# Sample-retention path: query scaling read from PSUM, the score product moved within its bank, and two Vector-engine steps rescheduled

A Trainium2 kernel in raw Bass, reviewed for correctness before it was run.

## The reference

~~~python
import math
import jax, jax.numpy as jnp
from jax import lax
import numpy as np
D_MODEL = 1024
BATCH = 1
SEQ = 1024
DEPTH = 1
DEC_BATCH = 8
DEC_SEQ = 8
PAST_LEN = 512
PAGE_SIZE = 128
DIFF_HEADS = 8
DIFF_HEAD_DIM = 64
DIFF_V_DIM = 2 * DIFF_HEAD_DIM
ROT_DIM = DIFF_HEAD_DIM // 4
ROPE_THETA = 500000.0
Q_BLOCK = 128
RET_HEADS = 4
RET_KEY_DIM = 256
RET_VALUE_DIM = 512
RET_THETA = 10000.0
RET_CHUNK = 128
FFN_HIDDEN = ((8 * D_MODEL // 3 + 255) // 256) * 256
NORM_EPS = 1e-5
NEG_INF = -1e30
DIFF_QK_W = DIFF_HEADS * 2 * DIFF_HEAD_DIM
DIFF_V_W = DIFF_HEADS * DIFF_V_DIM
RET_QK_W = RET_HEADS * RET_KEY_DIM
RET_V_W = RET_HEADS * RET_VALUE_DIM
IN_WIDTHS = (DIFF_QK_W, DIFF_QK_W, DIFF_V_W, RET_QK_W, RET_QK_W, RET_V_W, RET_V_W, D_MODEL, D_MODEL)
IN_W = sum(IN_WIDTHS)
kernel_name = "hybrid_diffattn_retention_decode_step"
F32 = jnp.float32
def rms_norm(x, g):
    xf = x.astype(F32)
    y = xf * lax.rsqrt(jnp.mean(xf * xf, axis=-1, keepdims=True) + NORM_EPS)
    return (y * g.astype(F32)).astype(x.dtype)
def rms_plain(xf):
    return xf * lax.rsqrt(jnp.mean(xf * xf, axis=-1, keepdims=True) + NORM_EPS)
def partial_rope(x, pos):
    half = ROT_DIM // 2
    freqs = jnp.exp(-math.log(ROPE_THETA) * jnp.arange(half, dtype=F32) * (2.0 / ROT_DIM))
    ang = pos[:, None] * freqs[None, :]
    cos = jnp.cos(ang)[None, :, None, None, :]
    sin = jnp.sin(ang)[None, :, None, None, :]
    xf = x.astype(F32)
    x1 = xf[..., :half]
    x2 = xf[..., half:ROT_DIM]
    out = jnp.concatenate([x1 * cos - x2 * sin, x2 * cos + x1 * sin, xf[..., ROT_DIM:]], axis=-1)
    return out.astype(x.dtype)
def ret_rotate(x, pos):
    half = RET_KEY_DIM // 2
    angle = jnp.exp(-math.log(RET_THETA) * jnp.linspace(0.0, 1.0, half, dtype=F32))
    ang = pos[:, None] * angle[None, :]
    cos = jnp.cos(ang)[None, :, None, :]
    sin = jnp.sin(ang)[None, :, None, :]
    xf = x.astype(F32).reshape(x.shape[:-1] + (half, 2))
    xe, xo = xf[..., 0], xf[..., 1]
    out = jnp.stack([xe * cos - xo * sin, xo * cos + xe * sin], axis=-1).reshape(x.shape)
    return out.astype(x.dtype)
def project_in(xn, w_in, pos):
    B, T = xn.shape[:2]
    splits = [int(s) for s in np.cumsum(IN_WIDTHS)[:-1]]
    qa, ka, va, qr, kr, vr, gr, gate_a, gate_b = jnp.split(xn @ w_in, splits, axis=-1)
    qa = partial_rope(qa.reshape(B, T, DIFF_HEADS, 2, DIFF_HEAD_DIM), pos)
    ka = partial_rope(ka.reshape(B, T, DIFF_HEADS, 2, DIFF_HEAD_DIM), pos)
    va = va.reshape(B, T, DIFF_HEADS, DIFF_V_DIM)
    qr = ret_rotate(qr.reshape(B, T, RET_HEADS, RET_KEY_DIM), pos)
    kr = ret_rotate(kr.reshape(B, T, RET_HEADS, RET_KEY_DIM), pos) * (RET_KEY_DIM ** -0.5)
    vr = vr.reshape(B, T, RET_HEADS, RET_VALUE_DIM)
    return qa, ka, va, qr, kr, vr, gr, gate_a, gate_b
def diff_scores(q, k, v, mask, lam):
    s = jnp.einsum('bqhcd,bkhcd->bhcqk', q, k).astype(F32) * (DIFF_HEAD_DIM ** -0.5)
    s = jnp.where(mask[None, None, None], s, NEG_INF)
    p = jax.nn.softmax(s, axis=-1)
    w = p[:, :, 0] - lam * p[:, :, 1]
    return jnp.einsum('bhqk,bkhe->bqhe', w.astype(v.dtype), v)
def diff_attn_prompt(q, k, v, lam):
    B, T = q.shape[:2]
    nb = T // Q_BLOCK
    qb = q.reshape(B, nb, Q_BLOCK, DIFF_HEADS, 2, DIFF_HEAD_DIM).swapaxes(0, 1)
    kpos = jnp.arange(T)
    def one_block(args):
        qi, bi = args
        qpos = bi * Q_BLOCK + jnp.arange(Q_BLOCK)
        return diff_scores(qi, k, v, qpos[:, None] >= kpos[None, :], lam)
    ob = lax.map(one_block, (qb, jnp.arange(nb)))
    return ob.swapaxes(0, 1).reshape(B, T, DIFF_HEADS, DIFF_V_DIM)
def diff_attn_sample(q, k_new, v_new, k_cache, v_cache, page_table, lam):
    DB, T = q.shape[:2]
    k_past = k_cache[page_table].reshape(DB, -1, DIFF_HEADS, 2, DIFF_HEAD_DIM)
    v_past = v_cache[page_table].reshape(DB, -1, DIFF_HEADS, DIFF_V_DIM)
    P = k_past.shape[1]
    k_all = jnp.concatenate([k_past, k_new], axis=1)
    v_all = jnp.concatenate([v_past, v_new], axis=1)
    mask = jnp.concatenate([jnp.ones((T, P), bool), jnp.tril(jnp.ones((T, T), bool))], axis=1)
    return diff_scores(q, k_all, v_all, mask, lam)
def ret_chunk(S, q, k, v, log_gamma):
    C = q.shape[1]
    idx = jnp.arange(C, dtype=F32)
    rel = idx[:, None] - idx[None, :]
    decay = jnp.where(rel >= 0, jnp.exp(log_gamma[:, None, None] * jnp.maximum(rel, 0.0)), 0.0)
    qk = jnp.einsum('bihd,bjhd->bhij', q, k) * decay[None]
    o = jnp.einsum('bhij,bjhe->bihe', qk, v)
    q_dec = jnp.exp((idx[:, None] + 1.0) * log_gamma[None, :])
    o = o + jnp.einsum('bihd,bhde->bihe', q * q_dec[None, :, :, None], S)
    k_dec = jnp.exp((C - 1.0 - idx)[:, None] * log_gamma[None, :])
    S_new = jnp.exp(C * log_gamma)[None, :, None, None] * S + jnp.einsum('bjhd,bjhe->bhde', k * k_dec[None, :, :, None], v)
    return S_new, o
def retention_prompt(q, k, v, log_gamma):
    B, T = q.shape[:2]
    nc = T // RET_CHUNK
    def chunks(x):
        return x.astype(F32).reshape((B, nc, RET_CHUNK) + x.shape[2:]).swapaxes(0, 1)
    S0 = jnp.zeros((B, RET_HEADS, RET_KEY_DIM, RET_VALUE_DIM), F32)
    S, o = lax.scan(lambda S, c: ret_chunk(S, c[0], c[1], c[2], log_gamma), S0, (chunks(q), chunks(k), chunks(v)))
    return S, o.swapaxes(0, 1).reshape(B, T, RET_HEADS, RET_VALUE_DIM)
def merge_out(oa, orr, gr, gate_a, gate_b, b_gate, subln_g, lam_init, w_pa, w_pb, w_o):
    B, T = oa.shape[:2]
    dtype = gr.dtype
    a = (rms_plain(oa.astype(F32)) * subln_g.astype(F32) * (1.0 - lam_init)).reshape(B, T, DIFF_V_W).astype(dtype)
    r = rms_plain(orr.astype(F32)).reshape(B, T, RET_V_W).astype(dtype) * jax.nn.silu(gr)
    ba, bb = jnp.split(b_gate, 2)
    m = jax.nn.sigmoid(gate_a + ba) * (a @ w_pa) + jax.nn.sigmoid(gate_b + bb) * (r @ w_pb)
    return m @ w_o
def swiglu(x, w_gu, w_down):
    g, u = jnp.split(x @ w_gu, 2, axis=-1)
    return (jax.nn.silu(g) * u) @ w_down
def setup_inputs(seed: int = 0) -> dict:
    key = jax.random.key(seed)
    ks = jax.random.split(key, 24)
    n_pages = PAST_LEN // PAGE_SIZE
    n_used = DEC_BATCH * n_pages
    n_phys = n_used + n_used // 4
    page_table = jax.random.permutation(ks[0], n_phys)[:n_used].reshape(DEC_BATCH, n_pages).astype(jnp.int32)
    def nrm(k, shape, scale):
        return scale * jax.random.normal(k, shape, F32)
    return {
        "x_prompt": nrm(ks[1], (BATCH, SEQ, D_MODEL), 1.0),
        "x_sample": nrm(ks[2], (DEC_BATCH, DEC_SEQ, D_MODEL), 1.0),
        "cache_k": nrm(ks[3], (DEPTH, n_phys, PAGE_SIZE, DIFF_HEADS, 2, DIFF_HEAD_DIM), 1.0),
        "cache_v": nrm(ks[4], (DEPTH, n_phys, PAGE_SIZE, DIFF_HEADS, DIFF_V_DIM), 1.0),
        "state_ret": nrm(ks[5], (DEPTH, DEC_BATCH, RET_HEADS, RET_KEY_DIM, RET_VALUE_DIM), 0.5),
        "page_table": page_table,
        "norm_mix_g": 1.0 + nrm(ks[6], (DEPTH, D_MODEL), 0.02),
        "w_in": nrm(ks[7], (DEPTH, D_MODEL, IN_W), D_MODEL ** -0.5),
        "b_gate": nrm(ks[8], (DEPTH, 2 * D_MODEL), 0.02),
        "lambda_q1": nrm(ks[9], (DEPTH, DIFF_HEAD_DIM), 0.1),
        "lambda_k1": nrm(ks[10], (DEPTH, DIFF_HEAD_DIM), 0.1),
        "lambda_q2": nrm(ks[11], (DEPTH, DIFF_HEAD_DIM), 0.1),
        "lambda_k2": nrm(ks[12], (DEPTH, DIFF_HEAD_DIM), 0.1),
        "subln_g": 1.0 + nrm(ks[13], (DEPTH, DIFF_V_DIM), 0.02),
        "w_pa": nrm(ks[14], (DEPTH, DIFF_V_W, D_MODEL), DIFF_V_W ** -0.5),
        "w_pb": nrm(ks[15], (DEPTH, RET_V_W, D_MODEL), RET_V_W ** -0.5),
        "w_o": nrm(ks[16], (DEPTH, D_MODEL, D_MODEL), D_MODEL ** -0.5),
        "norm_ffn_g": 1.0 + nrm(ks[17], (DEPTH, D_MODEL), 0.02),
        "w_gu": nrm(ks[18], (DEPTH, D_MODEL, 2 * FFN_HIDDEN), D_MODEL ** -0.5),
        "w_down": nrm(ks[19], (DEPTH, FFN_HIDDEN, D_MODEL), FFN_HIDDEN ** -0.5),
        "norm_final_g": 1.0 + nrm(ks[20], (D_MODEL,), 0.02),
    }
def reference(x_prompt, x_sample, cache_k, cache_v, state_ret, page_table,
              norm_mix_g, w_in, b_gate, lambda_q1, lambda_k1, lambda_q2, lambda_k2,
              subln_g, w_pa, w_pb, w_o, norm_ffn_g, w_gu, w_down, norm_final_g):
    T_p = x_prompt.shape[1]
    T_s = x_sample.shape[1]
    past = page_table.shape[1] * cache_k.shape[2]
    pos_p = jnp.arange(T_p, dtype=F32)
    pos_s = jnp.arange(T_s, dtype=F32) + past
    log_gamma = jnp.log(1.0 - jnp.exp2(-5.0 - jnp.arange(RET_HEADS, dtype=F32)))
    hp, hs = x_prompt, x_sample
    kp_l, vp_l, sp_l, ks_l, vs_l, ss_l = [], [], [], [], [], []
    for l in range(DEPTH):
        lam_init = 0.8 - 0.6 * math.exp(-0.3 * l)
        lam = (jnp.exp(jnp.sum(lambda_q1[l].astype(F32) * lambda_k1[l].astype(F32)))
               - jnp.exp(jnp.sum(lambda_q2[l].astype(F32) * lambda_k2[l].astype(F32))) + lam_init)
        xn = rms_norm(hp, norm_mix_g[l])
        qa, ka, va, qr, kr, vr, gr, g_a, g_b = project_in(xn, w_in[l], pos_p)
        oa = diff_attn_prompt(qa, ka, va, lam)
        s_p, orr = retention_prompt(qr, kr, vr, log_gamma)
        hp = hp + merge_out(oa, orr, gr, g_a, g_b, b_gate[l], subln_g[l], lam_init, w_pa[l], w_pb[l], w_o[l])
        hp = hp + swiglu(rms_norm(hp, norm_ffn_g[l]), w_gu[l], w_down[l])
        kp_l.append(ka)
        vp_l.append(va)
        sp_l.append(s_p.astype(x_prompt.dtype))
        xn = rms_norm(hs, norm_mix_g[l])
        qa, ka, va, qr, kr, vr, gr, g_a, g_b = project_in(xn, w_in[l], pos_s)
        oa = diff_attn_sample(qa, ka, va, cache_k[l], cache_v[l], page_table, lam)
        s_s, orr = ret_chunk(state_ret[l].astype(F32), qr.astype(F32), kr.astype(F32), vr.astype(F32), log_gamma)
        hs = hs + merge_out(oa, orr, gr, g_a, g_b, b_gate[l], subln_g[l], lam_init, w_pa[l], w_pb[l], w_o[l])
        hs = hs + swiglu(rms_norm(hs, norm_ffn_g[l]), w_gu[l], w_down[l])
        ks_l.append(ka)
        vs_l.append(va)
        ss_l.append(s_s.astype(state_ret.dtype))
    y_prompt = rms_norm(hp, norm_final_g)
    y_sample = rms_norm(hs, norm_final_g)
    return (y_prompt, y_sample, jnp.stack(kp_l), jnp.stack(vp_l), jnp.stack(sp_l),
            jnp.stack(ks_l), jnp.stack(vs_l), jnp.stack(ss_l))
_drawn_inputs = setup_inputs
def setup_inputs(seed=0):
    import zlib
    import numpy as np
    out = dict(_drawn_inputs(seed))
    spreads = {}
    factors = {'b_gate': 8.0,
     'lambda_q1': 8.0,
     'lambda_k1': 8.0,
     'subln_g': 6.538,
     'norm_ffn_g': 4.284,
     'norm_final_g': 2.957}
    for name, (base, spread) in spreads.items():
        noise = np.random.default_rng([zlib.crc32(name.encode()), seed]).standard_normal(out[name].shape)
        drawn = base * np.exp(spread * noise) if base else spread * noise
        out[name] = __import__('jax').numpy.asarray(drawn.astype(out[name].dtype))
    for name, factor in factors.items():
        out[name] = (out[name] * factor).astype(out[name].dtype)
    return out
~~~

## The kernel before

This version passed the check below.

Parts that the change does not touch are left out, as marked.

~~~python
import math
from contextlib import ExitStack
import numpy as np
import concourse.bass as bass
from concourse import mybir
F = mybir.dt.float32
R = mybir.dt.float32r
I32 = mybir.dt.int32
BF = mybir.dt.bfloat16
ALU = mybir.AluOpType
ACT = mybir.ActivationFunctionType
AX = mybir.AxisListType
D = 1024
TP = 1024
DB, DS = 8, 8
TS = DB * DS
T = TP + TS
NT = TP // 128 + 1
SAMPLE = NT - 1
KD = D // 128
PAST, PAGE = 512, 128
NPG = PAST // PAGE
N_PHYS = 40
DH, DHD, DV = 8, 64, 128
RH, RK, RV = 4, 256, 512
CH = 128
NC = TP // CH
FFN = 2816
NEG = -1e30
EPS = 1e-5
LAM_INIT = 0.8 - 0.6 * math.exp(-0.3 * 0)
WN = 512
N_TM = 14
N_FM = 8
N_GU = FFN // 256
DOWN_K = [8, 8, 6]
CHUNKS = [(0, 384), (384, 384), (768, 320)]
RING = 6
QA, KA, VA, QR, KR, VR = 0, 1024, 2048, 3072, 4096, 5120
PW = N_TM * WN
G_R, G_A, G_B = 0, 2048, 3072
W_TM, W_FM = 0, N_TM
W_PA = W_FM + N_FM
W_PB = W_PA + 2
W_O = W_PB + 4
W_GU = W_O + 2
W_DN = W_GU + N_GU
N_W = W_DN + 2 * len(DOWN_K)
W_NK = [KD] * W_DN + [k for k in DOWN_K for _ in range(2)]
PAIRS = FFN // 128
HT, HC = T // 2, T // 4
SLOTS = KD
FRONT = 3
OPERANDS = {True: ("A11", "A12", "A21", "A22"), False: ("A11", "S2", "A12", "S3", "S1", "A22", "S4")}
V_STEPS = {True: ("g", "h"), False: ("u2", "c11", "g", "u3", "c22", "u4", "c21", "h1", "c12", "g2", "h")}
S_STEPS = {True: ("sig",), False: ("p1", "sig", "sig2")}
V_LAST = ("g0", "h0", "g1", "h1", "g", "h")
S_LAST = ("sig0", "sig1", "sig")
# ... lines 59 to 74 left out
N_OPERANDS = operand(PAIRS)
DN_PART = [(0, 2), (2, 3), (3, NT)]
LAST_ORDER = [*range(NT - 4), SAMPLE, *range(NT - 4, NT - 1)]
def dn_place(w, t):
    return banks_before(w) + (LAST_ORDER.index(t) if w == N_W - 1 else t)
BY_DVE = [5, 6, 7]
PIECES = 2 * KD - len(BY_DVE) - 4
# ... lines 82 to 112 left out
def hybrid_layer(nc, x_prompt, x_sample, cache_k, cache_v, state_ret, page_table, norm_mix_g, w_in, b_gate,
# ... lines 114 to 118 left out
    sb = lambda name, shape, dt=F, st=ctx: st.enter_context(nc.sbuf_tensor(name, shape, dt))
    sem = lambda name: ctx.enter_context(nc.semaphore(name))
    proj = nc.dram_tensor("proj", [T, PW], F).ap()
    gates = nc.dram_tensor("gates", [4 * D, T], F).ap()
    a_t = nc.dram_tensor("a_t", [D, T], F).ap()
    r_t = nc.dram_tensor("r_t", [2 * D, T], F).ap()
    h_t = nc.dram_tensor("h_t", [FFN, T], F).ap()
# ... lines 126 to 172 left out
    psum = ctx.enter_context(nc.psum_tensor("psum", [128, 8, 512], F))
# ... lines 174 to 427 left out
    X_GROUPS = [1, 2, NT - 3]
# ... lines 429 to 482 left out
    VR_I = 5
    G_TM = 0
# ... lines 485 to 612 left out
    NQ = TP // 128
    STEPS = DH * NQ
# ... lines 615 to 618 left out
    HALF = TP // 2
    VR_UNITS = 4 * NT
    G_VR = 2 * NT * VR_I
    SB_, TB, XB, VB = 0, 4, 5, 6
# ... lines 623 to 663 left out
    X_AT = {}
# ... lines 665 to 671 left out
    X_LAST = ("O", 2 * DH - 1)
    X_ORDER = [("K", 0), ("Q", 0)] + [X_AT[n] for n in range(STEPS) if n in X_AT] + [X_LAST]
    X_LOADS = [x for x in X_ORDER if x[0] != "O"]
# ... lines 675 to 678 left out
    AHEAD, TAIL = 12, 6
    N_GROUPS = VR_UNITS * KD
# ... lines 681 to 692 left out
    UNITS_OF = {n: [u for u in range(VR_UNITS) if unit_beat(u) == n] for n in range(-1, STEPS + 1)}
# ... lines 694 to 1027 left out
    W_KR, W_VR = 6, 10
    G_KR = NT * W_KR
    DEC_AHEAD, DEC_BEAT = 8, 35
    assert DEC_AHEAD + DEC_BEAT * DB == VR_UNITS * KD
    ST, SN, PT_, BM, BQ = 0, 1, 2, 4, 5
    PAGES_OUT = NPG + 1
# ... lines 1034 to 1390 left out
    KT = RK // 128
    VT = RV // 128
    CHB = RH * NC
    BT, BO, BU, BR, BG, BN, BA = 0, 1, 2, 3, 4, 6, 7
    ROWS = 4 * N_FM
    LAG, BEAT = 4 * 24, 21
    G_FM = banks_before(W_FM)
    assert LAG + BEAT * CHB == 24 * ROWS
    fm_at = [0]
    def fm_view(p, *shape):
# ... lines 1401 to 1404 left out
        return x.rearrange("p (a b) -> p a b", a=shape[0]) if len(shape) == 2 else x
    n_state = [fm_view(128, KT, RV) for _ in range(4)]
    state = fm_view(128, KT, RV)
    r_rows = fm_view(128, RV)
    qk_t = fm_view(128, 2 * KT, 128)
    rv_in_at = fm_at[0]
    rv_in = fm_view(128, RV)
# ... lines 1412 to 1419 left out
    nr_gate = gain[:, 512:768].rearrange("p (b n) -> p b n", b=VT)
    nqk_t = gain[:, 768:1024].rearrange("p (k n) -> p k n", n=TS)
    np_t = gain[0:TS, 768:896]
    n_qdec = gain[:, 1024:1088]
    decay = [rope_flat[:, 133 * s:133 * (s + 1)] for s in range(2)]
    st = ExitStack()
    for half in ("high", "low"):
        sb(f"under_{half}", [128, KD * T], F, st)
    xs_flat = sb("xs_flat", [128, KD * 128], F, st)
    st.close()
    p_high, p_low, p_t = tail_r[:, 0:128], tail_r[:, 128:256], xs_flat[:, 128:256]
    rv_high, rv_low = (tail_r[:, KD * 128 + a:KD * 128 + a + RV] for a in (rv_at, rv_in_at))
    q_own = xs_flat[:, 256:512].rearrange("p (k b r) -> p k b r", k=KT, r=16)
    k_dec_high, k_dec_low = (tail_r[:, 512 + RK * s:512 + RK * (s + 1)] for s in range(2))
    SG0 = 2 * T
    own_k = edge[:, 2944:3200]
    n_decay = edge[0:TS, 3200:3200 + TS]
    r_sq = [o_square_sum[s][:, 0:1] for s in range(2)]
    nr_var = sums[0][:, 0:1]
    root_v, root_y, root_z, root_seed = (x[:, 0:1] for x in (o_var, o_rstd, o_newton, o_seed))
    rc_loaded = sem("rc_loaded")
    rv_loaded = sem("rv_loaded")
    own_k_loaded = sem("own_k_loaded")
    own_v_loaded = sem("own_v_loaded")
    gate_mul = sem("gate_mul")
    rd_loaded = [sem("rd_loaded0"), sem("rd_loaded1")]
    rg_loaded = sem("rg_loaded")
    rg_stored = sem("rg_stored")
    rt_full = sem("rt_full")
    rt_read = sem("rt_read")
    kv_split = sem("kv_split")
    qk_full = sem("qk_full")
    pt_ready = sem("pt_ready")
    upd_full = sem("upd_full")
    state_ready = sem("state_ready")
    ro_full = sem("ro_full")
    rsq_ready = sem("rsq_ready")
    rvar_ready = sem("rvar_ready")
    rnorm_ready = sem("rnorm_ready")
    rr_full = sem("rr_full")
    r_ready = sem("r_ready")
    state_stored = sem("state_stored")
    n_loaded = sem("n_loaded")
    ng_loaded = sem("ng_loaded")
    n_stored = sem("n_stored")
    ns_loaded = [sem(f"ns_loaded{s}") for s in range(4)]
    ns_stored = [sem(f"ns_stored{s}") for s in range(4)]
    nt_full = sem("nt_full")
    nt_read = sem("nt_read")
    nq_ready = sem("nq_ready")
    nqk_full = sem("nqk_full")
    np_ready = sem("np_ready")
    own_ready = sem("own_ready")
    nu_full = sem("nu_full")
    ns_ready = sem("ns_ready")
    nr_full = sem("nr_full")
    nr_read = sem("nr_read")
    nn_ready = sem("nn_ready")
    nrr_full = sem("nrr_full")
    n_ready = sem("n_ready")
    def gate_bank(q):
        return {3 * ROWS - 2: BA, 3 * ROWS - 1: BG}.get(q, BG + q % 2)
    def row_bank(c):
        return BN if c == CHB - 1 else BR
    def gate_holder(q):
        return max(v for v in range(3 * ROWS - 3) if gate_bank(v) == gate_bank(q))
    def chunk_kg(c):
        return LAG + BEAT * c
    QUAD_BANKS = (BO, BR, BN, BA)
    QUAD_AT = {}
    for g in range(2 * RH):
        mark = 24 * (4 * g + 1) + 14
        at = mark if g == 0 else chunk_kg(-(-(mark - 11 - LAG) // BEAT)) + 11
        QUAD_AT[at], QUAD_AT[at + 6] = 2 * g, 2 * g + 1
    STORE_AT = {at + 8 + 2 * j: (n // 2, j) for at, n in QUAD_AT.items() if n % 2 for j in range(4)}
    RELOAD_AT = {at + 9: (g + 1, j) for at, (g, j) in STORE_AT.items()}
    HIGH_AT = [3, 6, 15, 16, 18, 20, 22]
    LOW_AT = [5, 8, 17, 18, 20, 22, 23]
    LOAD_AT = {11: 3, 13: 4, 20: 5, 22: 6, 23: 7}
    def state_rows(x, i, b):
        return x[0, b, i, :, :].rearrange("(k p) e -> p k e", p=128)
    def gate_rows(x, i, n):
        return x[i * RV:(i + 1) * RV, n * 128:(n + 1) * 128].rearrange("(b e) n -> e b n", e=128)
    def sample_rows(x, i):
        return x[i * RV:(i + 1) * RV, TP:T].rearrange("(b e) n -> e b n", e=128)
    def sp_load_qk_inputs(sp, i):
        sp.wait_ge(ns_ready, 2 * DB * i)
        for x, col in ((nq_in, QR), (nk_in, KR)):
            sp.dma_start(x, proj[TP:T, i * RK + col:(i + 1) * RK + col]).then_inc(n_loaded, 16)
    def sp_load_inputs(sp, i):
        sp.dma_start(n_decay, c_ret_new[i]).then_inc(n_loaded, 16)
        sp.dma_start(n_qdec, c_ret_qdec[i]).then_inc(n_loaded, 16)
    def sp_load_own_rows(sp, i):
        sp.wait_ge(nrr_full, i)
        sp.dma_start(nv_in, proj[TP:T, i * RV + VR:(i + 1) * RV + VR]).then_inc(n_loaded, 16)
    def sp_gates(sp):
        def wait_gates(i):
            for s in range(2):
                sp.wait_ge(gate_stored[s], 16 * (1 + 2 * (i + 1)))
        def load_state(g, j):
            if g >= 1:
                sp.wait_ge(ns_stored[j], 16 * g)
            if g < 2 * RH:
                sp.dma_start(n_state[j], state_rows(state_ret, g // 2, g % 2 * 4 + j)).then_inc(ns_loaded[j], 16)
        def store_state(g, j):
            sp.wait_ge(ns_ready, 8 * g + 4 + j + 1)
            sp.dma_start(state_rows(ret_sample, g // 2, g % 2 * 4 + j), n_state[j]).then_inc(ns_stored[j], 16)
        def store_gate(row):
            s = row % 2
            sp.wait_ge(gate_ready, row + 1)
            sp.dma_start(gates[row * 128:(row + 1) * 128, :], edge[:, s * T:(s + 1) * T]).then_inc(gate_stored[s], 16)
        def load_decay(i):
            if i >= 2:
                sp.wait_ge(rnorm_ready, NC * (i - 1))
                sp.wait_ge(state_ready, 2 * NC * (i - 1))
                sp.wait_ge(ns_ready, 2 * DB * (i - 1))
            sp.dma_start(decay[i % 2], c_ret[i]).then_inc(rd_loaded[i % 2], 16)
        def load_chunk(c):
            if c >= 1:
                sp.wait_ge(rt_full, c)
                sp.wait_ge(kv_split, 4 * c - 2)
            i, n = divmod(c, NC)
            for x, col in ((rq_in, QR), (rk_in, KR)):
                sp.dma_start(x, proj[n * 128:(n + 1) * 128, i * RK + col:(i + 1) * RK + col]).then_inc(rc_loaded, 16)
        def load_values(c):
            sp.wait_ge(upd_full, 2 * c)
            i, n = divmod(c, NC)
            sp.dma_start(rv_in, proj[n * 128:(n + 1) * 128, i * RV + VR:(i + 1) * RV + VR]).then_inc(rv_loaded, 16)
        def own_rows(g, j, width, col):
# ... lines 1549 to 1611 left out
            yield 24 * ROWS + 5
            sp.wait_ge(upd_full, 2 * CHB)
            sp.dma_start(edge[:, SG:SG + T], gates[G_A:G_A + 128, :]).then_inc(sg_loaded, 16)
            store_gate(ROWS - 1)
        for s in range(2):
            sp.sem_inc(gate_stored[s], 16)
        sp.wait_ge(a_ready, 2 * DH)
        for j in range(4):
            load_state(0, j)
        load_decay(0)
        load_decay(1)
        load_chunk(0)
        load_values(0)
        load_own_values(0)
        for s in range(2):
            sp.wait_ge(a_stored[s], 16 * DH)
        beside = Beside(gate_steps())
        beside.to(LAG + 2)
        load_chunk(1)
        for c in range(CHB):
            at = chunk_kg(c)
            beside.to(at + 6)
            if c:
                store_rows(c - 1)
            beside.to(at + 10)
            if c + 1 < CHB:
                load_values(c + 1)
            beside.to(at + 12)
            load_gate(c)
            beside.to(at + 14)
            if c % NC == NC - 1:
                sp.wait_ge(state_ready, 2 * c + 2)
                sp.dma_start(ret_prompt[0, 0, c // NC, :, :].rearrange("(k p) e -> p k e", p=128), state).then_inc(
                    state_stored, 16)
            beside.to(at + 16)
            if c + 2 < CHB:
                load_chunk(c + 2)
            if c % NC == 2 and 2 <= c // NC + 1 < RH:
                load_decay(c // NC + 1)
        beside.to(math.inf)
        store_rows(CHB - 1)
        sp.wait_ge(rg_stored, 16 * CHB)
        sp.wait_ge(state_stored, 16 * RH)
        sp.wait_ge(n_stored, 16 * RH)
        for s in range(2):
            sp.wait_ge(gate_stored[s], 16 * (1 + ROWS // 2))
    def pe_gates(pe):
        issued = {"inner": 0, "rows": 0, "quads": 0}
        def sample_piece(row, x):
            g, r = divmod(row, 4)
            i, m = divmod(row, 8)
            if (m, x) == (0, 12):
                pe.wait_ge(n_loaded, 80 * (i + 1) if i else 32)
                pe.wait_ge(n_ready, i)
                for src, a in ((nq_in, 0), (nk_in, KT)):
                    for b in range(KT):
                        last = nc.tensor.transpose(psum[:, BN, (a + b) * TS:(a + b + 1) * TS],
                                                   src[:, b * 128:(b + 1) * 128], ident[0:TS, 0:TS])
                last.then_inc(nt_full, 1)
            if (m, x) == (0, 17):
                pe.wait_ge(nt_read, i + 1)
                for b in range(KT):
                    last = nc.tensor.matmul(psum[0:TS, BN, 0:TS], nqk_t[:, KT + b, :], nqk_t[:, b, :], start=b == 0,
                                            stop=b == KT - 1)
                last.then_inc(nqk_full, 1)
            if (r, x) == (1, 6):
                pe.wait_ge(ns_ready, 8 * g)
                if m == 1:
                    pe.wait_ge(np_ready, i + 1)
                    pe.wait_ge(nq_ready, i + 1)
                    nc.tensor.matmul(psum[:, BA, :], np_t, nv_in, start=True, stop=False)
                for j in range(4):
                    pe.wait_ge(ns_loaded[j], 16 * (g + 1))
                for b in range(KT):
                    for j in range(4):
                        last = nc.tensor.matmul(psum[32 * j:32 * j + 16, BA, :], q_own[:, b, g % 2 * 4 + j, :],
                                                n_state[j][:, b, :], start=m == 5 and b == 0, stop=b == KT - 1)
                last.then_inc(nr_full, 1)
            if 24 * row + x in QUAD_AT:
                quad = QUAD_AT[24 * row + x]
                of, b = divmod(quad, 2)
                if b == 0:
                    pe.wait_ge(own_ready, of + 2)
                    pe.wait_ge(own_v_loaded, 64 * (of + 1))
                    pe.wait_ge(nr_read, 3 * (of // 2) + (3 if of % 2 else 1))
                pe.wait_ge(rnorm_ready, issued["inner"])
                pe.wait_ge(r_ready, issued["rows"])
                pe.wait_ge(ns_ready, 4 * quad)
                for q, bank in enumerate(QUAD_BANKS):
                    nc.tensor.matmul(psum[:, bank, :], own_k[32 * q:32 * q + DS, b * 128:(b + 1) * 128],
                                     own_v[32 * q:32 * q + DS, :], start=True, stop=True,
                                     tile_position=(32 * q, 0)).then_inc(nu_full, 1)
                issued["quads"] += 1
            if (m, x) == (7, 4):
                pe.wait_ge(nn_ready, i + 1)
                pe.wait_ge(ns_ready, 2 * DB * (i + 1))
                for v in range(VT):
                    last = nc.tensor.transpose(psum[:, BN, v * 128:(v + 1) * 128], nr_rows[:, v * 128:(v + 1) * 128],
                                               ident[:, :])
                last.then_inc(nrr_full, 1)
        def last_row():
            row = ROWS - 1
            w, m, s = W_FM + row // 4, row % 4, row // 4 % 2
            for k in range(KD):
                for c, (a, width) in enumerate(CHUNKS):
                    q = 3 * row + c
                    if k == 0 and c == 1:
                        pe.wait_ge(ns_ready, 2 * DB * RH)
                    elif k == 0:
                        pe.wait_ge(bank_free, RING + G_FM + gate_holder(q) + 1)
                    sample_piece(row, 3 * k + c)
                    for n, (wt, x) in enumerate(((w_h, xt_h1), (w_h, xt_l1), (w_l, xt_h1))):
                        last = nc.tensor.matmul(psum[:, gate_bank(q), 0:width], wt[s][:, k, m * 128:(m + 1) * 128],
                                                x[:, k, a:a + width], start=k == 0 and n == 0, stop=k == KD - 1 and n == 2)
                    if k == KD - 1:
                        last.then_inc(bank_full, 1)
                    elif c == 2:
                        last.then_inc(xt_free, 1)
                    yield
        def gate_groups():
            for q in range(3 * ROWS - 3):
                row, c = divmod(q, 3)
                w, m, s, (a, width) = W_FM + row // 4, row % 4, row // 4 % 2, CHUNKS[c]
                if q == 0:
                    pe.wait_ge(out_read, STEPS)
# ... lines 1737 to 1755 left out
        def transposes(c):
            pe.wait_ge(rc_loaded, 32 * (c + 1))
            pe.wait_ge(pt_ready, c)
            for x, a in ((rq_in, 0), (rk_in, KT)):
                for k in range(KT):
                    last = nc.tensor.transpose(psum[:, BT, (a + k) * 128:(a + k + 1) * 128], x[:, k * 128:(k + 1) * 128],
                                               ident[:, :])
            last.then_inc(rt_full, 1)
        def products(c):
            pe.wait_ge(rt_read, c + 1)
            for k in range(KT):
                last = nc.tensor.matmul(psum[:, BT, 0:128], qk_t[:, KT + k, :], qk_t[:, k, :], start=k == 0,
                                        stop=k == KT - 1)
            last.then_inc(qk_full, 1)
        def update(c, k):
# ... lines 1771 to 1784 left out
        def across(c):
            for k in range(KT):
                last = nc.tensor.matmul(psum[:, BO, :], qk_t[:, k, :], state[:, k, :], start=False, stop=k == KT - 1)
            last.then_inc(ro_full, 1)
        def rows_out(c):
# ... lines 1790 to 1826 left out
    def act_gates(act):
        def sample_piece(row, x):
            g, r = divmod(row, 4)
            i, m = divmod(row, 8)
            if (m, x) == (0, 14):
                act.wait_ge(nt_full, i + 1)
                act.wait_ge(nr_full, 2 * i)
                if i == 0:
                    act.wait_ge(a_stored[1], 16 * DH)
                nc.scalar.copy(nqk_t, psum[:, BN, 0:2 * KT * TS].rearrange("p (k n) -> p k n", n=TS)).then_inc(nt_read, 1)
            if (r, x) == (1, 2):
                act.wait_ge(own_k_loaded, 64 * (g + 1))
# ... lines 1839 to 1879 left out
                    sample_piece(row, x)
                    if row == ROWS - 1 and x in HIGH_AT:
                        act_refill(act, 0, HIGH_AT.index(x))
            yield 24 * ROWS
            for c in range(3):
                unit(3 * ROWS - 3 + c)
            act_refill(act, 0, KD - 1)
        beside = Beside(gate_steps())
        def chunk_t(c):
            act.wait_ge(rt_full, c + 1)
            act.wait_ge(ro_full, c)
            nc.scalar.copy(qk_t, psum[:, BT, :].rearrange("p (k n) -> p k n", n=128)).then_inc(rt_read, 1)
        def chunk_decay(c):
            i = c // NC
            act.wait_ge(rd_loaded[i % 2], 16 * (i // 2 + 1))
            act.wait_ge(rc_loaded, 32 * (c + 1))
            act.wait_ge(upd_full, 2 * c)
            nc.scalar.activation(k_dec_high, rk_in, ACT.Copy, scale=decay[i % 2][:, 129:130]).then_inc(kv_split, 1)
        def values_high(c):
            act.wait_ge(rv_loaded, 16 * (c + 1))
            act.wait_ge(kv_split, 4 * c + 2)
            nc.scalar.copy(rv_high, rv_in).then_inc(kv_split, 1)
        beside.to(LAG - 7)
        chunk_t(0)
        chunk_decay(0)
        beside.to(LAG - 3)
        values_high(0)
        for c in range(CHB):
            at = chunk_kg(c)
            beside.to(at + 4)
            act.wait_ge(ro_full, c + 1)
            act.wait_ge(rr_full, c)
            act.wait_ge(rvar_ready, c - 1 if c else 0)
            nc.scalar.activation(r_rows, psum[:, BO, :], ACT.Square, scale=decay[c // NC % 2][:, 128:129],
                                 accum_out=r_sq[c % 2]).then_inc(rsq_ready, 1)
            if c + 1 < CHB:
                beside.to(at + 9)
                chunk_decay(c + 1)
                beside.to(at + 11)
                chunk_t(c + 1)
                beside.to(at + 13)
                values_high(c + 1)
        beside.to(math.inf)
    def dve_root(dve, z, seed):
        v, y = root_v, root_y
        dstep.wait(dve)
        dstep.done(nc.vector.tensor_scalar(seed, v.bitcast(I32), 1, None, ALU.logical_shift_right))
        dstep.wait(dve)
        dstep.done(nc.vector.tensor_scalar(y.bitcast(I32), seed, -1.0, float(0x5f3759df), ALU.mult, ALU.add))
        dstep.wait(dve)
        for c in (-3.0, -12.0, -768.0):
            dstep.done(nc.vector.scalar_tensor_tensor(z, y, v, y, ALU.mult, ALU.mult))
            dstep.wait(dve)
            dstep.done(nc.vector.scalar_tensor_tensor(y, z, c, y, ALU.add, ALU.mult))
            dstep.wait(dve)
        dstep.done(nc.vector.tensor_scalar(y, y, -1.0 / 8192.0, None, ALU.mult))
        dstep.wait(dve)
    def dve_gates(dve):
        def sample_piece(row, x):
            g, r = divmod(row, 4)
            i, m = divmod(row, 8)
            if (m, x) == (0, 16):
                dve.wait_ge(nt_read, i + 1)
                dve.wait_ge(n_loaded, 80 * (i + 1))
                dve.wait_ge(nr_full, 2 * i)
                for b in range(KT):
                    for h in range(2):
                        last = nc.vector.tensor_tensor(
                            q_own[:, b, 4 * h:4 * h + 4, 8 * h:8 * h + 8],
                            nqk_t[:, b, 32 * h:32 * h + 32].rearrange("p (j t) -> p j t", t=DS),
                            n_qdec[:, 32 * h:32 * h + 32].rearrange("p (j t) -> p j t", t=DS), ALU.mult)
                last.then_inc(nq_ready, 1)
            if (m, x) == (0, 20):
                dve.wait_ge(nqk_full, i + 1)
                dve.wait_ge(nq_ready, i + 1)
                dstep.done(nc.vector.memset(np_t, 0.0))
                dstep.wait(dve)
                for h in range(2):
                    last = nc.vector.tensor_tensor(
                        np_t.rearrange("p (j r) -> p j r", r=32)[:, :, 8 * h:8 * h + 8],
                        psum[0:TS, BN, 32 * h:32 * h + 32].rearrange("p (j t) -> p j t", t=DS),
                        n_decay[:, 32 * h:32 * h + 32].rearrange("p (j t) -> p j t", t=DS), ALU.mult)
                last.then_inc(np_ready, 1)
            if 24 * row + x - 1 in QUAD_AT:
                quad = QUAD_AT[24 * row + x - 1]
                of, b = divmod(quad, 2)
                dve.wait_ge(rd_loaded[of // 2 % 2], 16 * (of // 4 + 1))
                dve.wait_ge(nr_full, of + 1)
                for q, bank in enumerate(QUAD_BANKS):
                    dve.wait_ge(nu_full, 4 * quad + q + 1)
                    s = n_state[q][:, b, :]
                    nc.vector.scalar_tensor_tensor(s, s, decay[of // 2 % 2][:, 131:132], psum[:, bank, :], ALU.mult,
                                                   ALU.add).then_inc(ns_ready, 1)
            if (m, x) == (5, 9):
                dve.wait_ge(nr_full, 2 * (i + 1))
                dve.wait_ge(nr_read, 3 * i + 1)
                nc.vector.tensor_tensor(nr_rows, nr_rows, psum[:, BA, :], ALU.add).then_inc(nr_read, 1)
            if (m, x) == (5, 15):
                dve.wait_ge(nr_read, 3 * i + 3)
                dstep.done(nc.vector.tensor_scalar(root_v, nr_var, 1.0 / RV, EPS, ALU.mult, ALU.add))
                dve_root(dve, root_z, root_seed)
                nc.vector.tensor_scalar(nr_rows, nr_rows, root_y, None, ALU.mult).then_inc(nn_ready, 1)
                dve.wait_ge(nn_ready, i + 1)
            if (m, x) == (7, 6):
                dve.wait_ge(nrr_full, i + 1)
                dve.wait_ge(ng_loaded, 16 * (i + 1))
                turned = psum[:, BN, :].rearrange("p (v j r) -> p v j r", v=VT, r=32)
                for h in range(2):
                    rows_h = nr_gate[:, :, 32 * h:32 * h + 32].rearrange("p v (j t) -> p v j t", t=DS)
                    last = nc.vector.tensor_tensor(rows_h, turned[:, :, :, 8 * h:8 * h + 8], rows_h, ALU.mult)
                last.then_inc(n_ready, 1)
        def unit(q):
            row, c = divmod(q, 3)
            a, width = CHUNKS[c]
            raw = edge[:, row % 2 * T + a:row % 2 * T + a + width]
            dve.wait_ge(sg_ready, q + 1)
            nc.vector.tensor_tensor(raw, raw, edge[:, SG0 + 384 * (q % 2):SG0 + 384 * (q % 2) + width],
                                    ALU.mult).then_inc(gate_mul, 1)
            if c == 2:
                dve.wait_ge(gate_mul, q + 1)
                dve.sem_inc(gate_ready, 1)
        def gate_steps():
            for row in range(ROWS):
                for x in range(24):
                    yield 24 * row + x
                    if x % 8 == 0 and 0 < 3 * row + x // 8 <= 48:
                        unit(3 * row + x // 8 - 1)
                    sample_piece(row, x)
                    if row == ROWS - 1 and x in LOW_AT:
                        dve_refill(dve, 0, LOW_AT.index(x))
        dve.wait_ge(a_ready, 2 * DH)
        dve.wait_ge(bank_full, G_FM)
        for s in range(2):
            dve.wait_ge(a_stored[s], 16 * DH)
        dstep.done(nc.vector.memset(q_own, 0.0))
        nc.vector.memset(own_k, 0.0).then_inc(own_ready, 1)
        dstep.wait(dve)
        beside = Beside(gate_steps())
        def between(c):
            i = c // NC
            dve.wait_ge(rd_loaded[i % 2], 16 * (i // 2 + 1))
            dve.wait_ge(qk_full, c + 1)
            dve.wait_ge(ro_full, c)
            dstep.done(nc.vector.tensor_tensor(p_t, psum[:, BT, 0:128], decay[i % 2][:, 0:128], ALU.mult))
            dstep.done(nc.vector.tensor_tensor(p_high, psum[:, BT, 0:128], decay[i % 2][:, 0:128], ALU.mult))
            dstep.wait(dve)
            nc.vector.tensor_tensor(p_low, p_t, p_high.bitcast(F), ALU.subtract).then_inc(pt_ready, 1)
        def keys_low(c):
            i = c // NC
            dve.wait_ge(kv_split, 4 * c + 1)
            nc.vector.scalar_tensor_tensor(k_dec_low, rk_in, decay[i % 2][:, 129:130], k_dec_high.bitcast(F), ALU.mult,
                                           ALU.subtract).then_inc(kv_split, 1)
        def values_low(c):
            dve.wait_ge(kv_split, 4 * c + 3)
            nc.vector.tensor_tensor(rv_low, rv_in, rv_high.bitcast(F), ALU.subtract).then_inc(kv_split, 1)
        def new_state(c, k):
            i, n = divmod(c, NC)
            dve.wait_ge(upd_full, 2 * c + k + 1)
            dve.wait_ge(ro_full, c + 1)
            if n == 0:
                dve.wait_ge(state_stored, 16 * i)
                last = nc.vector.tensor_copy(state[:, k, :], psum[:, BU, :])
            else:
                last = nc.vector.scalar_tensor_tensor(state[:, k, :], state[:, k, :], decay[i % 2][:, 130:131],
                                                      psum[:, BU, :], ALU.mult, ALU.add)
            last.then_inc(state_ready, 1)
        def gated(c):
            dve.wait_ge(rr_full, c + 1)
            dve.wait_ge(rg_loaded, 16 * (c + 1))
            slot = r_gate.rearrange("p b n -> p (b n)")
            nc.vector.tensor_tensor(slot, psum[:, row_bank(c), :], slot, ALU.mult).then_inc(r_ready, 1)
        def normalise(c):
            dve.wait_ge(rsq_ready, c + 1)
            dstep.done(nc.vector.tensor_scalar(root_v, r_sq[c % 2], 1.0 / RV, EPS, ALU.mult, ALU.add))
            z, seed = psum[:, BR, 0:1], psum[:, BR, 1:2]
            dve_root(dve, z, seed.bitcast(I32))
            dve.sem_inc(rvar_ready, 1)
            nc.vector.tensor_scalar(r_rows, psum[:, BO, :], decay[c // NC % 2][:, 128:129], root_y, ALU.mult,
                                    ALU.mult).then_inc(rnorm_ready, 1)
        beside.to(LAG - 5)
        keys_low(0)
        beside.to(LAG - 3)
        between(0)
        beside.to(LAG - 2)
        values_low(0)
        for c in range(CHB):
            at = chunk_kg(c)
            beside.to(at + 4)
            if c:
                gated(c - 1)
            new_state(c, 0)
            beside.to(at + 7)
            normalise(c)
            beside.to(at + 9)
            new_state(c, 1)
            if c + 1 < CHB:
                beside.to(at + 11)
                keys_low(c + 1)
                beside.to(at + 14)
                values_low(c + 1)
                beside.to(at + 16)
                between(c + 1)
        beside.to(math.inf)
        gated(CHB - 1)
        dve_refill(dve, 0, KD - 1)
    def xin(n, width):
        if n < NT:
            return gain[:, 0:width] if n % 2 == 0 else edge[:, T:T + width]
        return edge[:, 0:width] if n % 2 else edge[:, T:T + width]
    h_keep = nc.dram_tensor("h_keep", [T, D], F).ap()
    READ_BY = {"A11": "c11", "S2": "u2", "A12": "c11", "S3": "u3", "S1": "u4", "A22": "c21", "S4": "c12"}
    def fast_no(n, name):
        return 7 * (n - FRONT) + OPERANDS[False].index(name)
    s1_sum, s2_sum = (gain[:, 512 * i:512 * (i + 1)].rearrange("p (k n) -> p k n", n=128) for i in range(2))
    part_a, part_b = edge[:, 0:HT], edge[:, HT:T]
    def part_c(n):
        return edge[:, T * (1 + n % 2):T * (1 + n % 2) + HT]
    def part_d(n):
        return edge[:, T * (1 + n % 2) + HT:T * (2 + n % 2)]
    def halves(x):
        return x.rearrange("p (c n) -> p c n", c=2)
    def both(n, name):
        bank = 2 * (fast_no(n, name) % 4)
        return psum[:, bank:bank + 2, 0:HC]
    def op_h(o):
        return w_h[0][:, o % SLOTS, :].rearrange("p (k n) -> p k n", n=128)
    def op_l(o):
        return w_l[0][:, o % SLOTS, :].rearrange("p (k n) -> p k n", n=128)
    def op_source(n, name):
        if name in ("S1", "S2"):
            return s1_sum if name == "S1" else s2_sum
        up, h = {"A11": (0, 0), "A12": (0, 1), "A21": (1, 0), "A22": (1, 1), "S3": (1, 0), "S4": (0, 1)}[name]
        return stage[h][:, :, 256 * up + 128 * (n % 2):256 * up + 128 * (n % 2) + 128]
    def t_piece(t, k, low):
        i = 4 * (t - 1) + k
        if low:
            return tail_r[:, 2 * HT + HT * i:2 * HT + HT * (i + 1)]
        if i >= 14:
            return tail_r[:, HT * (i - 14):HT * (i - 13)]
        x = (w_h if i < 7 else w_l)[1][:, :, :].rearrange("p k n -> p (k n)")
        return x[:, HT * (i % 7):HT * (i % 7 + 1)]
    def t_sum(t, k):
        i = 4 * (t - 1) + k
        return tail_f[:, 2 * HT + HT * i:2 * HT + HT * (i + 1)]
    def x_piece(name, k, low):
        if name[0] == "T":
            return t_piece(int(name[1]), k, low)
        kb, half = k + 4 * (name[1] == "2"), name[2] == "2"
        return (xt_l2 if low else xt_h2)[:, kb, HT * half:HT * (half + 1)]
    T_SUM_AT = {(0, "g"): 0, (0, "h"): 1, (1, "g"): 2, (1, "h"): 3}
    T_LOW_AT = {(0, "h"): 0, (1, "g"): 1, (1, "h"): 2, (2, "g"): 3}
    def stage_loads(n):
        return W_GU * 32 + 64 * (n // 2 + 1)
    def op_after(q):
# ... lines 2134 to 2139 left out
    SG = 2 * T
    G_M, G_O, G_O1 = banks_before(W_PA), banks_before(W_O), banks_before(W_O) + NT
    G_GU, G_DN = banks_before(W_GU), banks_before(W_DN)
    N_MERGE = 3
    UNITS = D // 128
# ... lines 2145 to 2700 left out
def tables():
    f = np.float32
    pos = np.concatenate([np.arange(TP), np.tile(np.arange(DS) + PAST, DB)]).astype(f)
# ... lines 2704 to 2743 left out
_INS = ["x_prompt", "x_sample", "cache_k", "cache_v", "state_ret", "page_table", "norm_mix_g", "w_in", "b_gate",
        "lambda_q1", "lambda_k1", "lambda_q2", "lambda_k2", "subln_g", "w_pa", "w_pb", "w_o", "norm_ffn_g",
        "w_gu", "w_down", "norm_final_g"]
_OUTS = [(1, TP, D), (DB, DS, D), (1, 1, TP, DH, 2, DHD), (1, 1, TP, DH, DV), (1, 1, RH, RK, RV),
         (1, DB, DS, DH, 2, DHD), (1, DB, DS, DH, DV), (1, DB, RH, RK, RV)]
def kernel(**inputs):
# ... lines 2750 to 2753 left out
    for name, a in [*((n, inputs[n]) for n in _INS), *tables().items()]:
        a = np.ascontiguousarray(a)
        arrays[f"in_{name}_dram"] = a
        args.append(nc.dram_tensor(f"in_{name}_dram", a.shape, mybir.dt.from_np(a.dtype), kind="ExternalInput").ap())
    for i, shape in enumerate(_OUTS):
        args.append(nc.dram_tensor(f"out_{i}_dram", shape, F, kind="ExternalOutput").ap())
# ... lines 2760 to 2763 left out
~~~

## The change

The Vector engine builds `q_own` straight from the transposed queries in PSUM bank `BN`, so it no longer waits for the Scalar engine's copy into `nqk_t`. The score product moves to columns `NQK:NQK + TS` of the same bank, so that it leaves the transposed queries and keys in place. The sample root moves from step (5, 15) to (5, 19), and one chunk in eight normalises one step earlier, to fit the new timing. The arithmetic is meant to stay the same.

~~~diff
--- before.py
+++ after.py
@@ -1482,8 +1482,9 @@
     def row_bank(c):
         return BN if c == CHB - 1 else BR
     def gate_holder(q):
         return max(v for v in range(3 * ROWS - 3) if gate_bank(v) == gate_bank(q))
+    NQK = 2 * KT * TS
     def chunk_kg(c):
         return LAG + BEAT * c
     QUAD_BANKS = (BO, BR, BN, BA)
     QUAD_AT = {}
@@ -1670,9 +1671,9 @@
                 last.then_inc(nt_full, 1)
             if (m, x) == (0, 17):
                 pe.wait_ge(nt_read, i + 1)
                 for b in range(KT):
-                    last = nc.tensor.matmul(psum[0:TS, BN, 0:TS], nqk_t[:, KT + b, :], nqk_t[:, b, :], start=b == 0,
+                    last = nc.tensor.matmul(psum[0:TS, BN, NQK:NQK + TS], nqk_t[:, KT + b, :], nqk_t[:, b, :], start=b == 0,
                                             stop=b == KT - 1)
                 last.then_inc(nqk_full, 1)
             if (r, x) == (1, 6):
                 pe.wait_ge(ns_ready, 8 * g)
@@ -1938,16 +1939,16 @@
         def sample_piece(row, x):
             g, r = divmod(row, 4)
             i, m = divmod(row, 8)
             if (m, x) == (0, 16):
-                dve.wait_ge(nt_read, i + 1)
+                dve.wait_ge(nt_full, i + 1)
                 dve.wait_ge(n_loaded, 80 * (i + 1))
                 dve.wait_ge(nr_full, 2 * i)
                 for b in range(KT):
                     for h in range(2):
                         last = nc.vector.tensor_tensor(
                             q_own[:, b, 4 * h:4 * h + 4, 8 * h:8 * h + 8],
-                            nqk_t[:, b, 32 * h:32 * h + 32].rearrange("p (j t) -> p j t", t=DS),
+                            psum[:, BN, b * TS + 32 * h:b * TS + 32 * h + 32].rearrange("p (j t) -> p j t", t=DS),
                             n_qdec[:, 32 * h:32 * h + 32].rearrange("p (j t) -> p j t", t=DS), ALU.mult)
                 last.then_inc(nq_ready, 1)
             if (m, x) == (0, 20):
                 dve.wait_ge(nqk_full, i + 1)
@@ -1956,9 +1957,9 @@
                 dstep.wait(dve)
                 for h in range(2):
                     last = nc.vector.tensor_tensor(
                         np_t.rearrange("p (j r) -> p j r", r=32)[:, :, 8 * h:8 * h + 8],
-                        psum[0:TS, BN, 32 * h:32 * h + 32].rearrange("p (j t) -> p j t", t=DS),
+                        psum[0:TS, BN, NQK + 32 * h:NQK + 32 * h + 32].rearrange("p (j t) -> p j t", t=DS),
                         n_decay[:, 32 * h:32 * h + 32].rearrange("p (j t) -> p j t", t=DS), ALU.mult)
                 last.then_inc(np_ready, 1)
             if 24 * row + x - 1 in QUAD_AT:
                 quad = QUAD_AT[24 * row + x - 1]
@@ -1973,9 +1974,9 @@
             if (m, x) == (5, 9):
                 dve.wait_ge(nr_full, 2 * (i + 1))
                 dve.wait_ge(nr_read, 3 * i + 1)
                 nc.vector.tensor_tensor(nr_rows, nr_rows, psum[:, BA, :], ALU.add).then_inc(nr_read, 1)
-            if (m, x) == (5, 15):
+            if (m, x) == (5, 19):
                 dve.wait_ge(nr_read, 3 * i + 3)
                 dstep.done(nc.vector.tensor_scalar(root_v, nr_var, 1.0 / RV, EPS, ALU.mult, ALU.add))
                 dve_root(dve, root_z, root_seed)
                 nc.vector.tensor_scalar(nr_rows, nr_rows, root_y, None, ALU.mult).then_inc(nn_ready, 1)
@@ -2067,9 +2068,9 @@
             beside.to(at + 4)
             if c:
                 gated(c - 1)
             new_state(c, 0)
-            beside.to(at + 7)
+            beside.to(at + 6 if at % 8 == 2 else at + 7)
             normalise(c)
             beside.to(at + 9)
             new_state(c, 1)
             if c + 1 < CHB:
~~~

## The check

The check is the build for the chip, then a run in the instruction-level simulator with its race detector on. The run must end, and the outputs must be finite and agree with the reference within bounds. The ways it can end:

A. it passes
B. a data race: two accesses to the same memory (SBUF, PSUM or DRAM) that nothing orders, a PSUM bank conflict among them
C. a semaphore race: a wait that different increments can meet, or an increment or clear that is not ordered with a wait and can change what the wait sees
D. deadlock or hang: instructions wait on each other for ever, whether the build finds the cycle, the simulator stops, or the run times out
E. NaN or inf turns up in an output or on the way
F. wrong values: finite, but they differ from the reference by more than the check allows
G. a read of memory that was never written or still holds another tile's data, or an access out of bounds
H. the build refuses the kernel: no space, an operand or instruction that the hardware rules do not allow, or a check of the builder such as low-precision accumulation
I. the chip stops the program with an error

## The review, before the run

**Bank BN, steps (0, 12) to (0, 20): highest risk.** `KT` is 2 and `TS` is 64, so `NQK` = 256. The transposes fill columns 0 to 255 and the product now fills 256 to 319 on partitions 0 to 63.

- The tensor engine writes the transposes and raises `nt_full` to i + 1.
- The scalar engine waits for `nt_full`, copies the 256 columns to `nqk_t` and raises `nt_read`.
- The vector engine now also waits for `dve.wait_ge(nt_full, i + 1)`. It then makes four reads of `BN`, columns 0 to 127, on all 128 partitions, and raises `nq_ready`.
- The tensor engine at (0, 17) waits only for `pe.wait_ge(nt_read, i + 1)`, then writes `psum[0:TS, BN, NQK:NQK + TS]`.

Nothing orders the vector reads with that product. `nt_read` comes from the scalar copy, which does not follow the vector reads. The tensor engine's first wait for `nq_ready` is at (1, 6), thirteen steps later. In the old code both consumers followed `nt_read`, and the vector engine read SBUF.

The columns are disjoint, so no byte is overwritten. `start` clears written-bits over the bank but leaves the data. The bank is the same, however, and quadrants 0 and 1 are common to both accesses. The Trainium skill's PSUM page says that two engines on one bank and quadrant collide even at disjoint columns, and that PSUM must be guarded by bank and quadrant rather than by address.

**Scalar copy against vector read of BN.** At i = 0 and i = 1, `unit` on the vector engine waits for `sg_ready` at the same step, which probably follows the copy. At i = 2 the step is 400, and 3·16 + 2 = 50 exceeds 48, so no unit runs there. The last visible scalar signal is `rsq_ready` from step 394, before the copy at 398. Two engines can then read one bank together, which the same rule also forbids.

**Later writers of BN.** Quads start at 38, 149, 233, 338, 422, 527, 632 and 716, each with a second six steps later. None falls between (0, 12) and (1, 6) of any head, which are 12–30, 204–222, 396–414 and 588–606. The waits for `np_ready` and `nq_ready` at (1, 6) cover both vector reads before the next overwrite. Safe.

**`np_t` over `nqk_t`.** They share `gain` columns. The memset follows `nqk_full`, so the product has finished reading `nqk_t`. The next copy waits for `nr_full` at 2·i. Safe.

**`q_own`.** Rewriting waits for `nr_full` at 2·i, with two increments per head. Counts are unchanged.

**Moved root, (5, 19).** The steps are 139, 331, 523 and 715, before the consumer at (7, 4): 172, 364, 556 and 748. At 523 it now directly follows `normalise(20)`, which reads `root_y`. The `dstep` waits on later instructions of the in-order vector engine come before `root_y` is rewritten. The closing `nn_ready` wait protects the reverse order. Safe.

**Earlier normalise.** `at % 8 == 2` holds for c = 2, 10, 18 and 26. Only units 17 and 38 move behind a normalise. That normalise waits for `rsq_ready`, whose Square precedes the matching scalar unit. No cycle appears.

**Shapes, dtypes and numerics.** Each product has one PSUM and one SBUF input, both 4-byte. Columns `b * TS + 32 * h` match `nqk_t[:, b, 32 * h:...]`, and the old copy was fp32 to fp32, so values agree. Columns 256 to 319 are written before `nqk_full`. Column 320 is inside the 512-column bank.

**Least trusted place.** The unguarded pair on `BN`: the vector reads at (0, 16) and the tensor product at (0, 17). The open question is whether the race detector works by bank or by byte. By byte, nothing in this change overlaps and it would pass.

A 0.33, B 0.59, C 0.01, D 0.02, E 0.01, F 0.02, G 0.01, H 0.01, I 0.00

Forecast: B

## The result

The version failed with a data race.

~~~text
PsumBankConflict: PSUM bank conflict (core 0): DVE READ(psum) and the earlier PE WRITE(psum) both use PSUM bank 6, partitions 0-31, and nothing orders them: the earlier instruction is PE instruction #4810 and engine DVE is only synchronized with PE instructions through #4805. Two engines may not access one 2048-byte PSUM bank within the same 32-partition quadrant at the same time, reads included and whether or not their bytes overlap (here partitions 0-63 on PE and 0-127 on DVE): the bank is one single-ported RAM per partition and the hardware does not arbitrate. On trn2 the NEFF runs to completion and NRT reports TRAINIUM_NC_ERROR_TYPE_PSUM_COLLISION (NRT_EXEC_COMPLETED_WITH_ERR, code 1004), a colliding read can return corrupted data and a colliding Activation or DVE write is mostly dropped; measured for every pairing of a PE write, an Activation read or write and a DVE read or write in one block, clean across quadrants and across banks. Order the two with a semaphore wait, or put them on different banks. (neuron-cc's scheduler fences such pairs, in a pass concourse does not run; Tile serializes the accesses to each PSUM bank.)
Prior Instruction I-8955 :  PE Matmult out=[dt.float32@psum_set+3328:[[4096, 64], [1, 64]]] in=[dt.float32@gain_set+832:[[1088, 128], [1, 64]], dt.float32@gain_set+960:[[1088, 128], [1, 64]]] start_tensor_calc=False stop_tensor_calc=True tile_size=(128, 64) tile_position=(0, 0)  update:S[nqk_full]++1
Current Instruction I-25292 : DVE TensorTensor wait:S[nr_full]>=0 out=[dt.float32@xs_flat_set+256:[[1024, 128], [16, 4], [1, 8]]] in=[dt.float32@psum_set+3072:[[4096, 128], [1, 32]], dt.float32@gain_set+1024:[[1088, 128], [1, 32]]] op=AluOpType.mult 
~~~

## The repair

A later version passed the same check. Against the failing version:

~~~diff
--- before.py
+++ after.py
@@ -1477,19 +1477,18 @@
     nn_ready = sem("nn_ready")
     nrr_full = sem("nrr_full")
     n_ready = sem("n_ready")
     def gate_bank(q):
         return {3 * ROWS - 2: BA, 3 * ROWS - 1: BG}.get(q, BG + q % 2)
     def row_bank(c):
         return BN if c == CHB - 1 else BR
     def gate_holder(q):
         return max(v for v in range(3 * ROWS - 3) if gate_bank(v) == gate_bank(q))
-    NQK = 2 * KT * TS
     def chunk_kg(c):
         return LAG + BEAT * c
     QUAD_BANKS = (BO, BR, BN, BA)
     QUAD_AT = {}
     for g in range(2 * RH):
         mark = 24 * (4 * g + 1) + 14
         at = mark if g == 0 else chunk_kg(-(-(mark - 11 - LAG) // BEAT)) + 11
         QUAD_AT[at], QUAD_AT[at + 6] = 2 * g, 2 * g + 1
     STORE_AT = {at + 8 + 2 * j: (n // 2, j) for at, n in QUAD_AT.items() if n % 2 for j in range(4)}
@@ -1663,29 +1662,29 @@
             i, m = divmod(row, 8)
             if (m, x) == (0, 12):
                 pe.wait_ge(n_loaded, 80 * (i + 1) if i else 32)
                 pe.wait_ge(n_ready, i)
                 for src, a in ((nq_in, 0), (nk_in, KT)):
                     for b in range(KT):
                         last = nc.tensor.transpose(psum[:, BN, (a + b) * TS:(a + b + 1) * TS],
                                                    src[:, b * 128:(b + 1) * 128], ident[0:TS, 0:TS])
                 last.then_inc(nt_full, 1)
-            if (m, x) == (0, 17):
+            if (m, x) == (0, 20):
                 pe.wait_ge(nt_read, i + 1)
+                pe.wait_ge(nq_ready, i + 1)
                 for b in range(KT):
-                    last = nc.tensor.matmul(psum[0:TS, BN, NQK:NQK + TS], nqk_t[:, KT + b, :], nqk_t[:, b, :], start=b == 0,
+                    last = nc.tensor.matmul(psum[0:TS, BN, 0:TS], nqk_t[:, KT + b, :], nqk_t[:, b, :], start=b == 0,
                                             stop=b == KT - 1)
                 last.then_inc(nqk_full, 1)
             if (r, x) == (1, 6):
                 pe.wait_ge(ns_ready, 8 * g)
                 if m == 1:
                     pe.wait_ge(np_ready, i + 1)
-                    pe.wait_ge(nq_ready, i + 1)
                     nc.tensor.matmul(psum[:, BA, :], np_t, nv_in, start=True, stop=False)
                 for j in range(4):
                     pe.wait_ge(ns_loaded[j], 16 * (g + 1))
                 for b in range(KT):
                     for j in range(4):
                         last = nc.tensor.matmul(psum[32 * j:32 * j + 16, BA, :], q_own[:, b, g % 2 * 4 + j, :],
                                                 n_state[j][:, b, :], start=m == 5 and b == 0, stop=b == KT - 1)
                 last.then_inc(nr_full, 1)
             if 24 * row + x in QUAD_AT:
@@ -1934,37 +1933,36 @@
             dstep.done(nc.vector.scalar_tensor_tensor(y, z, c, y, ALU.add, ALU.mult))
             dstep.wait(dve)
         dstep.done(nc.vector.tensor_scalar(y, y, -1.0 / 8192.0, None, ALU.mult))
         dstep.wait(dve)
     def dve_gates(dve):
         def sample_piece(row, x):
             g, r = divmod(row, 4)
             i, m = divmod(row, 8)
             if (m, x) == (0, 16):
-                dve.wait_ge(nt_full, i + 1)
+                dve.wait_ge(nt_read, i + 1)
                 dve.wait_ge(n_loaded, 80 * (i + 1))
                 dve.wait_ge(nr_full, 2 * i)
                 for b in range(KT):
                     for h in range(2):
                         last = nc.vector.tensor_tensor(
                             q_own[:, b, 4 * h:4 * h + 4, 8 * h:8 * h + 8],
                             psum[:, BN, b * TS + 32 * h:b * TS + 32 * h + 32].rearrange("p (j t) -> p j t", t=DS),
                             n_qdec[:, 32 * h:32 * h + 32].rearrange("p (j t) -> p j t", t=DS), ALU.mult)
                 last.then_inc(nq_ready, 1)
-            if (m, x) == (0, 20):
+            if (m, x) == (0, 23):
                 dve.wait_ge(nqk_full, i + 1)
-                dve.wait_ge(nq_ready, i + 1)
                 dstep.done(nc.vector.memset(np_t, 0.0))
                 dstep.wait(dve)
                 for h in range(2):
                     last = nc.vector.tensor_tensor(
                         np_t.rearrange("p (j r) -> p j r", r=32)[:, :, 8 * h:8 * h + 8],
-                        psum[0:TS, BN, NQK + 32 * h:NQK + 32 * h + 32].rearrange("p (j t) -> p j t", t=DS),
+                        psum[0:TS, BN, 32 * h:32 * h + 32].rearrange("p (j t) -> p j t", t=DS),
                         n_decay[:, 32 * h:32 * h + 32].rearrange("p (j t) -> p j t", t=DS), ALU.mult)
                 last.then_inc(np_ready, 1)
             if 24 * row + x - 1 in QUAD_AT:
                 quad = QUAD_AT[24 * row + x - 1]
                 of, b = divmod(quad, 2)
                 dve.wait_ge(rd_loaded[of // 2 % 2], 16 * (of // 4 + 1))
                 dve.wait_ge(nr_full, of + 1)
                 for q, bank in enumerate(QUAD_BANKS):
                     dve.wait_ge(nu_full, 4 * quad + q + 1)
~~~

## Which parts matter

Each of these was run through the same check:

- the repair without its part at lines 1486 to 1486 (from `NQK = 2 * KT * TS`) of the failing version: passed the check
- the repair without its part at lines 1682 to 1682 (from `pe.wait_ge(nq_ready, i + 1)`) of the failing version: passed the check
- the repair without its part at lines 1953 to 1955 (from `if (m, x) == (0, 20):`) of the failing version: passed the check
- only the part of the repair at lines 1672 to 1675 (from `if (m, x) == (0, 17):`) of the failing version: failed with a data race ("PsumBankConflict: PSUM bank conflict (core 0): DVE READ(psum) and the earlier Activation READ(psum) both use PSUM bank 6, partitions 0-31, and nothing orders them: the earlier instruction is Activation instruction #799 and engine DVE is only synchronized with Activation instructions through #798. Two engines may not access one 2048-byte PSUM bank within the same 32-partition quadrant at the same time, reads included and whether or not their bytes overlap (here partitions 0-127 on Activation and 0-127 on DVE): the bank is one single-ported RAM per partiti")
- the repair without its part at lines 1943 to 1943 (from `dve.wait_ge(nt_full, i + 1)`) of the failing version: failed with a data race ("PsumBankConflict: PSUM bank conflict (core 0): DVE READ(psum) and the earlier Activation READ(psum) both use PSUM bank 6, partitions 0-31, and nothing orders them: the earlier instruction is Activation instruction #799 and engine DVE is only synchronized with Activation instructions through #798. Two engines may not access one 2048-byte PSUM bank within the same 32-partition quadrant at the same time, reads included and whether or not their bytes overlap (here partitions 0-127 on Activation and 0-127 on DVE): the bank is one single-ported RAM per partiti")
- only the part of the repair at lines 1682 to 1682 (from `pe.wait_ge(nq_ready, i + 1)`) of the failing version: failed with a data race, as before

## Why

**The fault.** Bank `BN` (bank 6) lost the single chain that kept its users apart.

Before the change, the order was:
- transposes into `BN`
- `nt_full`
- Scalar copy into `nqk_t`
- `nt_read`
- product into `BN`
- `nqk_full`
- Vector read of `BN`

At (0, 16) the Vector engine read `nqk_t` in SBUF, so in these steps it touched `BN` only after `nqk_full`.

The change makes the step at (0, 16) read `psum[:, BN, b * TS + 32 * h:...]` after `dve.wait_ge(nt_full, i + 1)` in place of the wait for `nt_read`. The product at (0, 17) still waits only for `pe.wait_ge(nt_read, i + 1)`. `nt_read` is raised by the Scalar copy, which does not follow the Vector reads. Those reads announce their end through `nq_ready`, but in the lines shown the tensor engine first waits for it at (1, 6), after the product. Moving the product to columns 256 to 319 keeps the bytes apart but not the bank.

**The message.**
- The write is at `psum_set+3328`, which is 6·512 + 256, or bank `BN` at `NQK`. Its inputs at `gain_set+832` and `+960` are `nqk_t` blocks 1 and 3, so it is the b = 1 matmul. It also carries the `nqk_full` update.
- The read is at `psum_set+3072` with output `xs_flat_set+256`, so b = 0 and h = 0. Its wait `S[nr_full]>=0` is 2·i with i = 0.

So in the first head the tensor engine had issued the product before the first Vector read, with no semaphore between them. The Vector engine was synchronized only through #4805, and the write is #4810.

**A second unordered pair.** The Scalar copy and the Vector reads both follow `nt_full`, and no wait shown in either step makes one follow the other. The run with only the part at lines 1672 to 1675 no longer reported the first conflict. It failed on an Activation READ against a DVE READ of the same bank. The repair without its part at line 1943 failed with the same message. That message does not name a head.

**What cures it.** Two parts, each with its own job:
- `pe.wait_ge(nq_ready, i + 1)` in the part at 1672 to 1675 orders the product after the Vector reads.
- `dve.wait_ge(nt_read, i + 1)` at line 1943 orders the Vector reads after the Scalar copy.

Together they serialise the bank: transposes, Scalar read, Vector read, product, Vector read. This is real ordering, not silencing. The product may then return to columns 0 to 63, because the queries there have already been consumed. The Vector read of the product moves back to match. That change keeps the two ends consistent and adds no ordering.

**What has nothing to do with it.** In three separate runs the repair passed without deleting `NQK`, without dropping the `nq_ready` wait at (1, 6), and without the part that moves the Vector step from (0, 20) to (0, 23) and drops its own `nq_ready` wait. Dropping the (1, 6) wait alone failed as before. The shift of the root to (5, 19) and the earlier `normalise` stay in the passing version.

**Not settled.** No run separates the added `nq_ready` wait from the product's move to (0, 20) or from its column change; all three sit in one part, and the repair was not run without that part. A smaller repair would keep columns `NQK` and step (0, 17) and change only the two waits (not run). Whether the earlier step would bring a stall or a cycle cannot be told, since parts of the tensor engine's schedule are left out.

## On a chip

It could do harm wherever the accesses really overlap in time. The Trainium skill's PSUM page reports that a tensor write against a Vector read, and a Scalar read against a Vector read, on one bank and quadrant raise `PSUM_COLLISION` (status 1004) even at disjoint columns, and that colliding readers mostly get wrong data. Here that could put wrong queries into `q_own`, or wrong queries or keys into `nqk_t`.

## The review in hindsight

The review was right, in both letter and place. The deciding step was asking what `nt_read` proves once the Vector engine no longer reads the Scalar copy: "`nt_read` comes from the scalar copy, which does not follow the vector reads." It then found that the first `nq_ready` wait on the tensor engine comes after the product, and it applied the bank-and-quadrant rule instead of stopping at disjoint columns.

It also named the Scalar copy against the Vector read as a second pair. The runs of parts confirm that pair, although they do not confirm that i = 2 is the trip where it shows.

One real weakness is the weight left on a pass. "The open question is whether the race detector works by bank or by byte" held back a third of the chance, although the rule it had just cited calls the accesses a hardware conflict whatever the bytes.

## What to carry to other kernels

When an operand moves from an SBUF copy to the PSUM bank it was copied from, list every engine that touches that bank and find a chain of semaphore waits for each pair of accesses from different engines, reads against reads included. A wait on one reader's semaphore by itself says nothing about a second reader that was added beside it. Disjoint columns of one bank do not replace ordering when the partitions share a quadrant.
